# A change to a kernel

A Trainium2 kernel in Tile. Each change is traced through the code before it is run; then its result is given, and at the end why.

## The inputs

From the reference program:

~~~python
D_MODEL = 1024
BATCH = 1
SEQ = 1024
DEPTH = 1
MEM_LEN = 256
SSM_WIDTH = D_MODEL // 2
SSM_GROUP = 16
SSM_GROUPS = SSM_WIDTH // SSM_GROUP
SSM_STATE = 64
SSM_LOG_STEP_MIN = math.log(1e-3)
SSM_LOG_STEP_MAX = math.log(1e-1)
GLA_WIDTH = D_MODEL - SSM_WIDTH
GLA_HEADS = 4
GLA_DV = GLA_WIDTH // GLA_HEADS
GLA_DK = GLA_DV // 2
GLA_KEY_WIDTH = GLA_HEADS * GLA_DK
GLA_GATE_RANK = 16
GLA_TAU = 16.0
GLA_CHUNK = 16
MIX_WIDTH = SSM_WIDTH + GLA_WIDTH
IN_COLS = SSM_WIDTH + 2 * GLA_KEY_WIDTH + 2 * GLA_WIDTH + GLA_GATE_RANK
MEM_HEADS = 4
MEM_HEAD_DIM = D_MODEL // MEM_HEADS
D_FF = 4 * D_MODEL
DN_ALPHA = (2.0 * DEPTH) ** 0.25
DN_BETA = (8.0 * DEPTH) ** -0.25
LN_EPS = 1e-5
kernel_name = "hybrid_s5_gla_memxattn_deepnorm"
~~~

The reference program's inputs, by name, type and shape:

~~~text
x: float32 [1, 1024, 1024]
mem: float32 [1, 256, 1024]
emb_ln_g: float32 [1024]
emb_ln_b: float32 [1024]
mem_ln_g: float32 [1024]
mem_ln_b: float32 [1024]
w_in: float32 [1, 1024, 2064]
ssm_lam_re: float32 [1, 32, 64]
ssm_lam_im: float32 [1, 32, 64]
ssm_log_step: float32 [1, 32]
ssm_b_re: float32 [1, 32, 64, 16]
ssm_b_im: float32 [1, 32, 64, 16]
ssm_c_re: float32 [1, 32, 16, 64]
ssm_c_im: float32 [1, 32, 16, 64]
ssm_d: float32 [1, 32, 16]
w_glu: float32 [1, 512, 512]
b_glu: float32 [1, 512]
w_gate_up: float32 [1, 16, 256]
b_gate: float32 [1, 256]
gla_norm_g: float32 [1, 512]
w_out: float32 [1, 1024, 1024]
ln1_g: float32 [1, 1024]
ln1_b: float32 [1, 1024]
w_mq: float32 [1, 1024, 1024]
w_mkv: float32 [1, 1024, 2048]
w_mo: float32 [1, 1024, 1024]
ln2_g: float32 [1, 1024]
ln2_b: float32 [1, 1024]
w_ff1: float32 [1, 1024, 4096]
w_ff2: float32 [1, 4096, 1024]
ln3_g: float32 [1, 1024]
ln3_b: float32 [1, 1024]
~~~

## The kernel

This version passes the check below. Parts that the changes do not touch are left out, as marked.

~~~python
from contextlib import ExitStack, contextmanager
import concourse.bass as bass
import concourse.tile as tile
from concourse import mybir
from concourse._compat import with_exitstack
F32 = mybir.dt.float32
F32R = mybir.dt.float32r
I32 = mybir.dt.int32
U8 = mybir.dt.uint8
AF = mybir.ActivationFunctionType
ALU = mybir.AluOpType
AX = mybir.AxisListType
PSUM = bass.MemoryType.PSUM
DRAM = bass.MemoryType.DRAM
P = 128
D = 1024
SEQ = 1024
NT = SEQ // P
MEM = 256
NG = 32
NJ = NG // 2
SH = 16
T = 8
EPS = 1e-5
ALPHA = 2.0 ** 0.25
TAU = 16.0
LEVELS = (1, 2, 4, 8, 16, 32, 64)
MAGIC = 12582912.0
FP = 30
FA = 2.6
FB = 4
FT = 4
LIGHT = 191
MT = 64
ML = 15
GE = 2.6
GA = 8.0
MW = 3
MV0 = 3
MO0 = 2
MWR = 4
MWU = 7
MQK = 3
MVV = 11
MW1 = 3
MV1 = 3
MO1 = 3
MQ0 = 255
ON = 206
MWA = 15
LAGO = 3
MWS = 11
MW0 = 13
MD = 255
MU1 = 89
LEADU = 4
EDGE = 8
RE = 160
OE = 16
PP = 0
# ... lines 61 to 68 left out
TE = 1
CM = 255
GLN = 53
KE = 32
GD = (0,)
GB = 5.0
GC = 15
# ... lines 76 to 84 left out
):
    nc = tc.nc
    V = nc.vector
    A = nc.scalar
    G = nc.gpsimd
    PE = nc.tensor
# ... lines 91 to 93 left out
    NGRP = 16
    dram = ctx.enter_context(tc.tile_pool(name="dram", bufs=1, space=DRAM))
    h0_d = dram.tile([SEQ, D], F32, name="h0_d")
    u_d = dram.tile([512, T, P], F32, name="u_d")
    y_d = dram.tile([512, T, P], F32, name="y_d")
    gk_d = dram.tile([P, 2, SEQ], F32, name="gk_d")
    v_d = dram.tile([SEQ, 512], F32, name="v_d")
    sr_d = dram.tile([SEQ, 512], F32, name="sr_d")
    a_d = dram.tile([D, D], F32, name="a_d")
    vw_d = dram.tile([D, D], F32, name="vw_d")
    g_d = dram.tile([7, NGRP, P, 512], F32, name="g_d")
    p1_d = dram.tile([EDGE, P, 512], F32, name="p1_d")
    taps_d = dram.tile([NJ // 2, SH, 2, 2, 2 * P], F32, name="taps_d")
    const = ctx.enter_context(tc.tile_pool(name="const", bufs=1))
    small = ctx.enter_context(tc.tile_pool(name="small", bufs=4))
    rowp = ctx.enter_context(tc.tile_pool(name="rowp", bufs=1))
    rawp = ctx.enter_context(tc.tile_pool(name="rawp", bufs=4))
    wp = ctx.enter_context(tc.tile_pool(name="wp", bufs=5))
    arena = ctx.enter_context(tc.tile_pool(name="arena", bufs=9))
    stage = ctx.enter_context(tc.tile_pool(name="stage", bufs=2))
    psp = ctx.enter_context(tc.tile_pool(name="psp", bufs=2, space=PSUM))
    def slot(name, shape, dtype=F32):
        return arena.tile(shape, dtype, tag="s", name=name)
    def bank(tag="d", shape=(P, 512)):
        return psp.tile(list(shape), F32, tag=tag, bufs={"d": 3, "s": 3, "g": 2}[tag], name="ps_" + tag)
    def traced(e):
        return next(i for i in reversed(nc.cur_bb.bb.instructions) if i.engine == e.engine)
    @contextmanager
    def behind(*ins):
        with ExitStack() as z:
            for i in ins or (traced(V),):
                z.enter_context(tc.issue_after(i))
            yield
    def ts(e, o, i, s1, s2=None, op0=ALU.mult, op1=None):
        if s2 is None:
            e.tensor_scalar(out=o, in0=i, scalar1=s1, scalar2=None, op0=op0)
        else:
            e.tensor_scalar(out=o, in0=i, scalar1=s1, scalar2=s2, op0=op0, op1=op1)
    def tt(e, o, a, b, op):
        e.tensor_tensor(out=o, in0=a, in1=b, op=op)
    def stt(e, o, a, s, b, op0, op1):
        e.scalar_tensor_tensor(out=o, in0=a, scalar=s, in1=b, op0=op0, op1=op1)
    def act(o, i, f=AF.Copy, **kw):
        A.activation(out=o, in_=i, func=f, **kw)
    def split(hi, lo, src, scale=None, e=nc.vector):
        if scale is None:
            act(hi, src)
            tt(e, lo, src, hi.bitcast(F32), ALU.subtract)
        else:
            act(hi, src, scale=scale)
            stt(V, lo, src, scale, hi.bitcast(F32), ALU.mult, ALU.subtract)
    P3 = ((0, 0), (0, 1), (1, 0))
    def mm3(o, lhs, rhs, first, last, more=False):
        for n, (i, j) in enumerate(P3):
            PE.matmul(o, lhs(i), rhs(j), start=first and n == 0, stop=last and n == 2, skip_group_check=more)
    def rsqrt1(y, v, eps, t):
        vh, w = t[:, 0:1], t[:, 1:2]
        ts(V, vh, v, eps, -0.5, ALU.add, ALU.mult)
        ts(V, y.bitcast(I32), vh.bitcast(I32), -0.5, 1597463007.0 - 2.0 ** 30 - 2.0 ** 22, ALU.mult, ALU.add)
        for _ in range(3):
            stt(V, w, y, vh, y, ALU.mult, ALU.mult)
            stt(V, y, w, 1.5, y, ALU.add, ALU.mult)
    def rsqrt_n(y, v, eps, t):
        n = y.shape[1]
        vh, w = t[:, 0:n], t[:, n:2 * n]
        ts(V, vh, v, eps, -0.5, ALU.add, ALU.mult)
        ts(V, y.bitcast(I32), vh.bitcast(I32), -0.5, 1597463007.0 - 2.0 ** 30 - 2.0 ** 22, ALU.mult, ALU.add)
        for _ in range(3):
            tt(V, w, y, y, ALU.mult)
            tt(V, w, w, vh, ALU.mult)
            stt(V, y, w, 1.5, y, ALU.add, ALU.mult)
    ident = const.tile([P, P], F32, name="ident")
    G.memset(ident, 0.0)
    G.affine_select(out=ident, in_=ident, compare_op=ALU.not_equal, fill=1.0, base=0,
                    pattern=[[-1, P]], channel_multiplier=1)
    def eng(bits, i):
        return V if bits >> i & 1 else G
    def weight(src, shape, e=nc.vector, hl=None):
        raw = rawp.tile(shape, F32, tag="raw", name="raw")
        nc.sync.dma_start(out=raw, in_=src)
        if hl is None:
            hl = wp.tile([P, 2] + list(shape[1:]), F32R, tag="w", name="hl")
        split(hl[:, 0], hl[:, 1], raw, e=e)
        return hl
    def wcols(src, k0, c0, e=nc.vector, hl=None):
        return weight(src[k0 * P:(k0 + 2) * P, c0:c0 + 512].rearrange("(k p) n -> p k n", p=P), [P, 2, 512], e, hl)
    def ln_rows(g, b):
        r = rowp.tile([P, 2, D], F32, tag="row", name="row")
        for i, v in enumerate((g, b)):
            if len(v.shape) == 1:
                v = v.rearrange("(o n) -> o n", o=1)
            nc.sync.dma_start(out=r[:, i, :], in_=v.to_broadcast([P, D]))
        return r
    def norm_stats(xt, st=None):
        mv = small.tile([P, 2], F32, tag="mv", name="mv")
        tq = small.tile([P, 4], F32, tag="tq", name="tq")
        half_done = st is not None
        if not half_done:
            st = small.tile([P, 2, 6], F32, tag="st", name="st")
        for i in range(1 if half_done else 0, 2):
            V.bn_stats(out=st[:, i, :], in_=xt[:, i * 512:(i + 1) * 512])
        V.bn_aggr(out=mv, in_=st)
        rsqrt1(tq[:, 0:1], mv[:, 1:2], EPS, tq[:, 1:3])
        return mv, tq
# ... lines 198 to 214 left out
    def transposes(src_ap, dst):
        for b in range(2):
            pt = bank("s", (P, 4, P))
            for j in range(4):
                PE.transpose(pt[:, j, :], src_ap(4 * b + j), ident)
            hi, lo = dst(b)
            split(hi, lo, pt)
    act(small.tile([P, 1], F32, tag="sm2", name="a0"), ident[:, 0:1], AF.Tanh)
    mrow = slot("mrow", [P, 4, D])
    mnT = slot("mnT", [P, 2, 8, MEM], F32R)
    prm_s = slot("prm", [P, 4096])
# ... lines 226 to 254 left out
    lst = const.tile([P, 2], F32, name="lst")
# ... lines 256 to 259 left out
    G.tensor_copy(out=pm[64:80, :].rearrange("j (g p) -> j g p", g=2),
                  in_=lst[64:80, :].unsqueeze(2).to_broadcast([16, 2, 64]))
# ... lines 262 to 266 left out
    def h0(k, hl):
        return h0T[k // 4][hl][:, k % 4, :]
    class Filler:
        def __init__(self, *streams):
            self.streams = list(streams)
        def __iter__(self):
            for z in self.streams:
                yield from z
        def run(self, us=1e9):
            while us > 0 and self.streams:
                c = next(self.streams[0], None)
                if c is None:
                    self.streams.pop(0)
                else:
                    us -= c
    def alternate(*streams):
        streams = [(iter(z), n) for z, n in streams]
        while streams:
            for z in list(streams):
                for _ in range(z[1]):
                    c = next(z[0], None)
                    if c is None:
                        streams.remove(z)
                        break
                    yield c
    def mem_w(c0):
        bits = {0: MW, D: MV0}.get(c0, MV1 if c0 >= D else MW1)
        return [weight(w_mkv[kk * 512:(kk + 1) * 512, c0:c0 + 256].rearrange("(k p) n -> p k n", p=P), [P, 4, 256],
                       eng(bits, kk))
                for kk in range(2)]
    def mem_proj(ws):
        ps = bank("d", (P, 2, MEM))
        for dk in range(2):
            for k in range(8):
                mm3(ps[:, dk, :], lambda i: ws[k // 4][:, i, k % 4, dk * P:(dk + 1) * P],
                    lambda j: mnT[:, j, k, :], k == 0, k == 7)
            yield 2.6
        o = stage.tile([P, 2, 2, MEM], F32R, tag="kv", bufs=1, name="kvT")
        split(o[:, 0], o[:, 1], ps)
        return o
    def mem_load(h):
        ws = mem_w(h * 256)
        raws = []
        for ch in range(2):
            raw = rawp.tile([P, 4, 256], F32, tag="raw", name="wq")
            nc.sync.dma_start(out=raw, in_=w_mq[ch * 512:(ch + 1) * 512, h * 256:(h + 1) * 256]
                              .rearrange("(k p) n -> p k n", p=P))
            raws.append(raw)
        return ws, raws
    def mem_wqT(raw, tag):
        wq = wp.tile([P, 2, 2, 512], F32R, tag="w", name="wqT")
        for dk in range(2):
            ps = bank(tag, (P, 4, P))
            for ck in range(4):
                PE.transpose(ps[:, ck, :], raw[:, ck, dk * P:(dk + 1) * P], ident)
            split(wq[:, 0, dk, :], wq[:, 1, dk, :], ps.rearrange("p a c -> p (a c)"))
        return wq
    def mem_stream(heads, tag, room=None):
        nxt = mem_load(heads[0])
        yield 0
        for h in heads:
# ... lines 328 to 334 left out
            for r0 in range(0, D, 256):
# ... lines 336 to 341 left out
                st = stage.tile([P, 2, MEM], F32, tag="rt", bufs=3, name="ast")
# ... lines 343 to 352 left out
            for n in range(2):
                for mt in range(2):
# ... lines 355 to 359 left out
                    st = (prm_s[:, z:z + 512] if room is not None and z
                          else stage.tile([P, 512], F32, tag="rt", bufs=3, name="vst"))
# ... lines 362 to 365 left out
    def z_block(w, tok, t, epi):
        po = bank()
        for k in range(8):
            mm3(po, lambda i: tok(h0(k, i), t), lambda j: w[k // 2][:, j, k % 2, :], k == 0, k == 7)
        epi(t, po)
    def z_tm(w, tok, epi):
        for t in range(NT):
            z_block(w, tok, t, epi)
    def tok_block(ap, t):
        return ap[:, t * P:(t + 1) * P]
    def tok_stride(ap, t):
        return ap.rearrange("p (c t) -> p t c", t=T)[:, t, :]
    def load_x(tk):
        nc.sync.dma_start(out=xs[tk // 4][:, tk % 4, :], in_=x[tk * P:(tk + 1) * P, :])
# ... lines 380 to 395 left out
    def r_epi(t, po):
        th_ = stage.tile([P, 512], F32, tag="rt", bufs=3, name="rt")
        act(th_, po, AF.Tanh, scale=0.5)
        if srs:
            srs.pop()()
        stt(V, th_, th_, 1.0, po, ALU.add, ALU.mult)
        tt(eng(RE, t), th_, th_, ng, ALU.mult)
        srs.append(lambda: nc.scalar.dma_start(out=sr_d[t * P:(t + 1) * P, :], in_=th_))
    def embed(tk):
        xt = xs[tk // 4][:, tk % 4, :]
        layer_norm(xt, rows, LIGHT >> tk & 1)
        transposes(lambda k: xt[:, k * P:(k + 1) * P],
                   lambda b: tuple(h0T[b][hl][:, :, tk * P:(tk + 1) * P] for hl in range(2)))
        nc.scalar.dma_start(out=h0_d[tk * P:(tk + 1) * P, :], in_=xt)
    bglu = const.tile([P, 4], F32, name="bglu")
    bgate = const.tile([P, 2], F32, name="bgate")
    for tk in range(3):
        embed(tk)
        load_x(tk + 4)
        if tk == PP:
            pps = bank("g")
            PE.transpose(pps[:, 0:P], pm, ident)
            act(prm_s[:, 0:96], pps[:, 0:96])
            act(bglu, pps[:, 96:100], scale=0.5)
            act(bgate, pps[:, 100:102])
            cps = bank("g", (P, 2, 4, 64))
            for ri in range(2):
                for i in range(4):
                    for g in range(2):
                        PE.matmul(cps[64 * g:64 * g + 64, ri, i, :], cn[:, ri, i, :],
                                  ident.rearrange("p (j g h) -> p g j h", g=2, h=SH)[:, g], start=True, stop=True)
            act(prm_s[:, 2432:2944], cps.rearrange("p r i n -> p (r i n)"))
        if tk:
            z_block(wr, tok_block, tk - 1, r_epi)
    scr = prm_s[:, 0:1024].rearrange("p (a j) -> p a j", j=NJ)
    scr_n = [0]
    def pt(n=1):
        i = scr_n[0]
        scr_n[0] += n
        return scr[:, i, :] if n == 1 else scr[:, i:i + n, :]
    e = V
    prm = pt(6)
    lr, li, ls = prm[:, 0, :], prm[:, 2, :], prm[:, 4, :]
    cst = prm_s[:, 2432:2944]
    for tk in range(3, NT):
        embed(tk)
        if tk == 3:
            load_x(7)
        z_block(wr, tok_block, tk - 1, r_epi)
    wup = [prm_s[0:32, z:z + P] for z in (2304, 3968)]
    for a in range(2):
        for r in range(2):
            nc.sync.dma_start(out=wup[a][16 * r:16 * r + 16, :], in_=w_gate_up[:, a * P:(a + 1) * P])
    wg_raw = prm_s[:, 1664:1792].rearrange("p (k n) -> p k n", n=16)
    nc.sync.dma_start(out=wg_raw, in_=w_in[:, 2048:2064].rearrange("(k p) n -> p k n", p=P))
    wg = stage.tile([P, 8, 32], F32R, tag="cn", bufs=1, name="wg")
    split(wg[:, :, 0:16], wg[:, :, 16:32], wg_raw)
    glr = [prm_s[0:32, z:z + 512] for z in (1792, 3456)]
    for th in range(2):
        po = bank()
# ... lines 456 to 460 left out
    z_block(wr, tok_block, NT - 1, r_epi)
    wu = [wcols(w_in, 2 * kp, 0, eng(MWU, kp)) for kp in range(4)]
    split_u = traced(V)
    srs.pop()()
    def gate(th, a):
        po = bank("s")
        PE.matmul(po, wup[a], glr[th], start=True, stop=True)
        t1, t2 = (stage.tile([P, 512], F32, tag="rt", bufs=3, name="gst") for _ in range(2))
        act(t1, po, AF.Abs, bias=bgate[:, a:a + 1])
        act(t1, t1, AF.Exp, scale=-1.0)
        act(t1, t1, AF.Ln, bias=1.0)
        ts(V, t2, po, bgate[:, a:a + 1], 0.0, ALU.add, ALU.min)
        tt(V, t2, t2, t1, ALU.subtract)
        nc.sync.dma_start(out=gk_d[:, a, th * 512:(th + 1) * 512], in_=t2)
    gates = [(th, a) for th in range(2) for a in range(2)]
    par = rowp.tile([P, 2352], F32, tag="row", name="par")
    par_n = [0]
    def keep(*dims):
        n = 1
        for d in dims:
            n *= d
        o = par_n[0]
        par_n[0] += n
        names = "abcd"[:len(dims)]
        return par[:, o:o + n].rearrange("p (" + " ".join(names) + ") -> p " + " ".join(names),
                                         **dict(zip(names, dims)))
    C2 = keep(2, NJ, SH)
    V.tensor_copy(C2.rearrange("p r j h -> p (r j h)"), cst)
    Dt, ED = pt(), keep(NJ, SH)
    for gl in range(2):
        pr_ = slice(64 * gl, 64 * gl + SH)
        nc.sync.dma_start(out=Dt[pr_], in_=ssm_d[0].rearrange("(j g) h -> g h j", g=2)[gl])
        tt(G, ED[pr_], ident[pr_, pr_].unsqueeze(1).to_broadcast([SH, NJ, SH]),
           Dt[pr_].unsqueeze(2).to_broadcast([SH, NJ, SH]), ALU.mult)
    LOG2E, LN2H, LN2L = 1.4426950408889634, 0.693359375, -2.12194440e-4
    etmp = [pt() for _ in range(6)]
    def exp_parts(z):
        zc, n, r, em, sc, kk = etmp
        ex, ex1 = pt(), pt()
        ts(e, zc, z, 88.0, -90.0, ALU.min, ALU.max)
        ts(e, n, zc, LOG2E, MAGIC, ALU.mult, ALU.add)
        ts(e, n, n, MAGIC, op0=ALU.subtract)
        stt(e, r, n, -LN2H, zc, ALU.mult, ALU.add)
        stt(e, r, n, -LN2L, r, ALU.mult, ALU.add)
        ts(e, em, r, 1.0 / 5040)
        for c in (1.0 / 720, 1.0 / 120, 1.0 / 24, 1.0 / 6, 0.5, 1.0):
            stt(e, em, em, c, r, ALU.add, ALU.mult)
        ts(e, kk, n, 127.0, 0.0, ALU.add, ALU.max)
        ts(e, sc.bitcast(I32), kk, 8388608.0)
        stt(e, ex, em, 1.0, sc, ALU.add, ALU.mult)
        tt(e, em, em, sc, ALU.mult)
        stt(e, ex1, sc, -1.0, em, ALU.add, ALU.add)
        return ex, ex1
    def cmul(e, o_re, o_im, a_re, a_im, b_re, b_im, t):
        tt(e, o_re, a_re, b_re, ALU.mult)
        tt(e, t, a_im, b_im, ALU.mult)
        tt(e, o_re, o_re, t, ALU.subtract)
        tt(e, o_im, a_re, b_im, ALU.mult)
        tt(e, t, a_im, b_re, ALU.mult)
        tt(e, o_im, o_im, t, ALU.add)
    step, _ = exp_parts(ls)
    zre, zim = pt(), pt()
    tt(e, zre, lr, step, ALU.mult)
    tt(e, zim, li, step, ALU.mult)
    mag, mag1 = exp_parts(zre)
    kk, hh, x2, sn, cm1, cs = (pt() for _ in range(6))
    ts(e, kk, zim, 0.15915494309189535, MAGIC, ALU.mult, ALU.add)
    ts(e, kk, kk, MAGIC, op0=ALU.subtract)
    src = zim
    for c in (6.28125, 0.0019350051879882812, 3.0199159819e-07):
        stt(e, hh, kk, -c, src, ALU.mult, ALU.add)
        src = hh
    ts(e, hh, hh, 0.5)
    tt(e, x2, hh, hh, ALU.mult)
    f = [1.0]
    for i in range(1, 18):
        f.append(f[-1] * i)
    ts(e, sn, x2, -1.0 / f[15])
    for i, sg in ((13, 1), (11, -1), (9, 1), (7, -1), (5, 1), (3, -1)):
        stt(e, sn, sn, sg / f[i], x2, ALU.add, ALU.mult)
    stt(e, sn, sn, 1.0, hh, ALU.add, ALU.mult)
    ts(e, cs, x2, 1.0 / f[16])
    for i, sg in ((14, -1), (12, 1), (10, -1), (8, 1), (6, -1), (4, 1), (2, -1)):
        stt(e, cs, cs, sg / f[i], x2, ALU.add, ALU.mult)
    ts(e, cs, cs, 1.0, op0=ALU.add)
    stt(e, cm1, sn, -2.0, sn, ALU.mult, ALU.mult)
    stt(e, sn, sn, 2.0, cs, ALU.mult, ALU.mult)
    ts(e, cs, cm1, 1.0, op0=ALU.add)
    pw = keep(2, 9, NJ)
    tw = pt(4)
    G.memset(pw[:, 0, 0, :], 1.0)
    G.memset(pw[:, 1, 0, :], 0.0)
    tt(e, pw[:, 0, 1, :], mag, cs, ALU.mult)
    tt(e, pw[:, 1, 1, :], mag, sn, ALU.mult)
    n = 1
    while n < 8:
        bc = [pw[:, r, n, :].unsqueeze(1).to_broadcast([P, n, NJ]) for r in range(2)]
        cmul(e, pw[:, 0, n + 1:2 * n + 1, :], pw[:, 1, n + 1:2 * n + 1, :],
             pw[:, 0, 1:n + 1, :], pw[:, 1, 1:n + 1, :], bc[0], bc[1], tw[:, 0:n, :])
        n *= 2
    m8 = keep(NJ)
    tt(e, m8, mag, mag, ALU.mult)
    tt(e, m8, m8, m8, ALU.mult)
    tt(e, m8, m8, m8, ALU.mult)
    pr, pi_ = cs, sn
    for i in range(3):
        o = (pt(), pt())
        cmul(e, o[0], o[1], pr, pi_, pr, pi_, tw[:, 0, :])
        pr, pi_ = o
    E0 = keep(2, 16, NJ)
    E1 = keep(2, 8, NJ)
    te = pt(8)
    for Et, cnt in ((E0, 16), (E1, 8)):
        G.memset(Et[:, 0, 0, :], 1.0)
        G.memset(Et[:, 1, 0, :], 0.0)
        n = 1
        while n < cnt:
            bc = [z.unsqueeze(1).to_broadcast([P, n, NJ]) for z in (pr, pi_)]
            cmul(e, Et[:, 0, n:2 * n, :], Et[:, 1, n:2 * n, :], Et[:, 0, 0:n, :], Et[:, 1, 0:n, :],
                 bc[0], bc[1], te[:, 0:n, :])
            o = (pt(), pt())
            cmul(e, o[0], o[1], pr, pi_, pr, pi_, tw[:, 0, :])
            pr, pi_ = o
            n *= 2
    order = ExitStack()
    order.enter_context(behind(split_u))
    nre, den, fre, fim = (pt() for _ in range(4))
    tt(e, nre, mag1, cs, ALU.mult)
    tt(e, nre, nre, cm1, ALU.add)
    tt(e, den, lr, lr, ALU.mult)
    tt(e, fre, li, li, ALU.mult)
    tt(e, den, den, fre, ALU.add)
    V.reciprocal(den, den)
    aim = pw[:, 1, 1, :]
    tt(e, fre, nre, lr, ALU.mult)
    tt(e, hh, aim, li, ALU.mult)
    tt(e, fre, fre, hh, ALU.add)
    tt(e, fre, fre, den, ALU.mult)
    tt(e, fim, aim, lr, ALU.mult)
    tt(e, hh, nre, li, ALU.mult)
    tt(e, fim, fim, hh, ALU.subtract)
    tt(e, fim, fim, den, ALU.mult)
    Bb = keep(2, NJ, SH)
    b2 = prm_s[:, 1024:1792].rearrange("p (r j h) -> p r j h", r=3, j=NJ)
    for ri, b in enumerate((ssm_b_re, ssm_b_im)):
        nc.sync.dma_start(out=b2[:, ri], in_=b[0].rearrange("(j g) p h -> (g p) j h", g=2))
    cmul(G, Bb[:, 0], Bb[:, 1], b2[:, 0], b2[:, 1], fre.unsqueeze(2).to_broadcast([P, NJ, SH]),
         fim.unsqueeze(2).to_broadcast([P, NJ, SH]), b2[:, 2])
    mask = const.tile([P, 5, 64], U8, name="mask")
    mk = prm_s[:, 0:5 * P].rearrange("p (a t) -> p a t", a=5)
    ii, jj, xf, gt, ge = (mk[:, i, :] for i in range(5))
    ii, jj = ii.bitcast(I32), jj.bitcast(I32)
    G.iota(ii, pattern=[[1, P]], base=0, channel_multiplier=0)
    G.iota(jj, pattern=[[0, P]], base=0, channel_multiplier=1)
    tt(V, gt, ii, jj, ALU.is_gt)
    tt(V, ii, ii, jj, ALU.bitwise_xor)
    tt(V, xf, ii, gt, ALU.mult)
    def right(ap, s, two):
        return ap.rearrange("p (n w s) -> p n w s", w=2, s=s)[:, :, two, :]
    for li, s in enumerate(LEVELS[:5]):
        ts(V, ge, xf, float(s), op0=ALU.is_ge)
        stt(V, mask[:, li, :].rearrange("p (n s) -> p n s", s=s), right(xf, s, 1), float(2 * s),
            right(ge, s, 1), ALU.is_lt, ALU.mult)
    NB = 2
    class Batch:
        def __init__(self, bt):
            self.bt = bt
            sa = slot("s5", [P, 4096])
            def region(o, pat, **kw):
                n = 1
                for v in kw.values():
                    n *= v
                return sa[:, o:o + n].rearrange(pat, **kw)
            self.uT = region(0, "p (g c) -> p g c", g=2 * NB, c=P)
            self.Mt = region(512, "p (g j n) -> p g j n", j=NB, g=2, n=P)
            self.Wt = region(1024, "p (r j n) -> p r j n", r=2, j=NB, n=P)
            self.wtmp = region(1536, "p (r j n) -> p r j n", r=2, j=NB, n=P)
            self.S = region(1024, "p (r j c) -> p r j c", r=2, j=NB, c=P)
            self.rot = region(2048, "p (r j c) -> p r j c", r=2, j=NB, c=P)
            self.rs = region(2560, "p (r j c) -> p r j c", r=2, j=NB, c=P)
            self.Vt = region(3072, "p (r j t h) -> p r j t h", r=2, j=NB, t=9, h=SH)
            self.tmp = region(3648, "p (j c) -> p j c", j=NB, c=P)
            self.tmp9 = region(0, "p (r j t h) -> p r j t h", r=2, j=NB, t=9, h=SH)
    rows2 = [slice(0, 64), slice(64, 128)]
    def s5_t0(b):
        j0 = b.bt * NB
        js = slice(j0, j0 + NB)
        def outer(e, o, w, a, m, shape, signs):
            shape = [P] + shape
            for r in range(2):
                for q in range(2):
                    tt(e, (o, w)[r][:, q], a(q ^ r).to_broadcast(shape), m(r).to_broadcast(shape), ALU.mult)
            for q in range(2):
                if signs[q]:
                    tt(e, o[:, q], o[:, q], w[:, q], signs[q])
                else:
                    stt(e, o[:, q], o[:, q], -1.0, w[:, q], ALU.mult, ALU.subtract)
        outer(V, b.Vt, b.tmp9, lambda q: C2[:, q, js, :].unsqueeze(2),
              lambda r: pw[:, r, :, js].rearrange("p t j -> p j t").unsqueeze(3), [NB, 9, SH], (ALU.subtract, None))
        w_, t_ = (z.rearrange("p r j (t h) -> p r j t h", t=T) for z in (b.wtmp, b.rs))
        outer(V, w_, t_, lambda q: Bb[:, q, js, :].unsqueeze(2),
              lambda r: pw[:, r, 0:8, js].rearrange("p t j -> p j t")[:, :, ::-1].unsqueeze(3), [NB, T, SH],
              (ALU.subtract, ALU.add))
        w_, t_ = (z.rearrange("p r j (a b) -> p r j a b", a=8) for z in (b.rot, b.S))
        outer(eng(CM, b.bt), w_, t_, lambda q: E0[:, q, :, js].rearrange("p a j -> p j a").unsqueeze(2),
              lambda r: E1[:, r, :, js].rearrange("p a j -> p j a").unsqueeze(3), [NB, 8, 16], (ALU.subtract, ALU.add))
    def s5_t1(b):
        wps = bank("g", (P, 2 * NB, P))
        for r in range(2):
            for j in range(NB):
                PE.transpose(wps[:, r * NB + j, :], b.wtmp[:, r, j, :], ident)
        act(b.Wt.rearrange("p r j n -> p (r j n)"), wps.rearrange("p a n -> p (a n)"))
    def s5_t2(b):
        j0 = b.bt * NB
        taps = b.rs.rearrange("p r j c -> p (r j c)").rearrange("p (j n) -> p j n", j=NB)
        G.memset(taps[0:80, :, 0:P], 0.0)
        tps = [bank("g", (P, NB, P)) for _ in range(2)]
        prs = [slice(64 * gl, 64 * gl + SH) for gl in range(2)]
        for j in range(NB):
            for r in range(2):
# ... lines 681 to 683 left out
        for pr_, z in zip(prs, tps):
            act(taps[pr_, :, P + SH:2 * P], z[pr_, :, SH:P])
            tt(V, taps[pr_, :, P:P + SH], z[pr_, :, 0:SH], ED[pr_, j0:j0 + NB], ALU.add)
        td = taps_d[b.bt]
        for gl in range(2):
            nc.sync.dma_start(out=td[:, gl], in_=taps[64 * gl:64 * gl + SH])
# ... lines 690 to 692 left out
    def s5_m1(b):
        for g in range(2 * NB):
            r0 = (2 * b.bt * NB + g) * SH
            nc.sync.dma_start(out=b.uT[:, g, :], in_=u_d[r0:r0 + SH].rearrange("h t c -> t h c"))
    def s5_m2(b):
        js = slice(b.bt * NB, b.bt * NB + NB)
        rs, rot, tmp, S_, w_ = b.rs, b.rot, b.tmp, b.S, b.wtmp
        bps = bank("s", (P, 2, NB, P))
        for j in range(NB):
            for gl in range(2):
                for r in range(2):
                    PE.matmul(bps[gl * 64:gl * 64 + 64, r, j, :], b.Wt[:, r, j, gl * 64:gl * 64 + 64],
                              b.uT[:, 2 * j + gl, :], start=True, stop=True)
        ro = [rot[:, r].unsqueeze(1).to_broadcast([P, 2, NB, P]) for r in range(2)]
        tt(V, rs, bps, ro[0], ALU.mult)
        tt(V, w_, bps[:, ::-1], ro[1], ALU.mult)
        tt(V, rs[:, 0], rs[:, 0], w_[:, 0], ALU.add)
        tt(V, rs[:, 1], rs[:, 1], w_[:, 1], ALU.subtract)
        act(tmp, m8[:, js].unsqueeze(2).to_broadcast([P, NB, P]))
        G.memset(tmp[:, :, 0:1], 0.0)
        for r in range(2):
# ... lines 714 to 718 left out
        tt(V, S_[:, :, :, 1:P], rs[:, :, :, 0:P - 1], ro[0], ALU.mult)
        tt(V, w_[:, :, :, 1:P], rs[:, ::-1, :, 0:P - 1], ro[1], ALU.mult)
        for r in range(2):
            tt(V, S_[:, r, :, 1:P], S_[:, r, :, 1:P], w_[:, r, :, 1:P], (ALU.subtract, ALU.add)[r])
    def s5_m3(b):
        gl1 = b.rs.rearrange("p r j c -> p (r j) c").rearrange("p (j g) c -> p j g c", g=2)
        ys = [bank("s", (P, NB, P)) for _ in range(2)]
        for j in range(NB):
            for gl in range(2):
                PE.matmul(ys[gl][:, j, :], b.Mt[:, gl, j, :], b.uT[:, 2 * j + gl, :], start=True, stop=False)
            for r in range(2):
                for gl in range(2):
                    PE.matmul(ys[gl][:, j, :], b.Vt[rows2[gl], r, j, 1:9, :].rearrange("p t h -> p (t h)"),
                              b.S[rows2[gl], r, j, :], start=False, stop=r == 1)
        for gl, yps in enumerate(ys):
            y_ = gl1[:, :, gl, :]
            act(y_, yps, AF.Square, scale=0.21145921592587034)
# ... lines 736 to 739 left out
        for g in range(2 * NB):
            r0 = (2 * b.bt * NB + g) * SH
            nc.sync.dma_start(out=y_d[r0:r0 + SH].rearrange("h t c -> t h c"), in_=gl1[:, g, :])
    NBT = NJ // NB
    bat = {}
    def s5(stage_, i):
        if i < NBT:
            if stage_ is s5_t0:
                bat[i] = Batch(i)
            stage_(bat[i])
    s5(s5_t0, 0)
    order.close()
    qk = slot("qk", [P, 4, SEQ])
    G.memset(qk[:, 0, 0:1], 0.0)
    def z_fm(w, fo, th):
        po = bank()
        for k in range(8):
            mm3(po, lambda i: w[k // 2][:, i, k % 2, fo * P:(fo + 1) * P],
                lambda j: h0(k, j)[:, th * 512:(th + 1) * 512], k == 0, k == 7)
        return po
    wgl = []
    def z_stream():
        wqk = []
        for fo in range(4):
            us = stage.tile([P, T, P], F32, tag="kv", bufs=1, name="us")
# ... lines 765 to 782 left out
        for t in range(NT):
# ... lines 784 to 788 left out
            vs = stage.tile([P, 512], F32, tag="rt", bufs=3, name="vs")
# ... lines 790 to 820 left out
    dc, o = {}, 0
    for s in LEVELS + (P,):
        w = 2 * SEQ // s
        dc[s] = g1[:, o:o + w].rearrange("p (a t) -> p a t", a=2)
        o += w
    dc_all = g1[:, 0:o]
    nc.sync.dma_start(out=dc[1], in_=gk_d)
    for s in LEVELS:
        pair = dc[s].rearrange("p a (n w) -> p a n w", w=2)
        tt(V, dc[2 * s], pair[:, :, :, 0], pair[:, :, :, 1], ALU.add)
    act(dc_all, dc_all, AF.Exp, scale=1.0 / TAU)
    dcl = const.tile([P, 2, NT], F32, name="dcl")
    G.tensor_copy(out=dcl, in_=dc[P])
# ... lines 834 to 838 left out
        def __init__(self, name):
            self.t, self.name = {}, name
        def __call__(self, kh, th):
            if (kh, th) not in self.t:
                self.t[kh, th] = slot(f"{self.name}{kh}{th}", [P, 2, 4, 512], F32R)
            return self.t[kh, th]
        def lhs(self, k, i, t):
            return self(k // 4, t // 4)[:, i, k % 4, (t % 4) * P:(t % 4 + 1) * P]
        def rhs(self, k, j, th):
            return self(k // 4, th)[:, j, k % 4, :]
        def dst(self, t):
            return lambda b: tuple(self(b, t // 4)[:, hl, :, (t % 4) * P:(t % 4 + 1) * P] for hl in range(2))
    ya = Act("y")
    def y_split(th, k):
        hi, lo = (ya(0, th)[:, i, k, :].rearrange("p (c t) -> p c t", t=T) for i in range(2))
        with behind(traced(V), traced(A)):
            split(hi, lo, Y0[:, k, :].rearrange("p (t c) -> p c t", t=T)[:, th * 64:(th + 1) * 64, :], scale=0.25)
    R = []
    def res(t):
        return R[t // 4][:, t % 4, :]
    def load_res(th):
        R.append(slot(f"R{th}", [P, 4, D]))
        for t in range(4 * th, 4 * th + 4):
            nc.sync.dma_start(out=res(t), in_=h0_d[t * P:(t + 1) * P, :])
    ys = []
    def next_y():
        if ys:
            y_split(*ys.pop(0))
    def glu_stream():
# ... lines 868 to 874 left out
        for fo in range(4):
            for th in range(2):
                cs_ = slice(th * 512, (th + 1) * 512)
                po = bank()
                for k in range(4):
# ... lines 880 to 887 left out
    def out_stream():
        while ys:
            next_y()
        load_res(1)
# ... lines 892 to 905 left out
    Q = g2.rearrange("p (a h t) -> p a h t", a=2, h=2)
    K = qk[:, 2:4, :]
    Am = g3.rearrange("p (c h t) -> p c h t", c=8, h=4)
    S = stage.tile([P, 2, P], F32, tag="cn", bufs=1, name="S")
# ... lines 910 to 912 left out
    hrow = [slice(0, 64), slice(64, 128)]
    def pick(ap, s, two):
        return ap.rearrange("p a (n w s) -> p a n w s", w=2, s=s)[:, :, :, two, :]
    def scores(c, s, po):
        for a in range(2):
            xr = Q[:, a, :, c * P:(c + 1) * P].rearrange("p h (n w s) -> p h n w s", w=2, s=s)[:, :, :, 1, :]
            PE.matmul(po[:, 2 * a:2 * a + 2], K[:, a, c * P:(c + 1) * P], xr, start=True, stop=True)
    prod = y1f[:, 0:2048].rearrange("p (a t) -> p a t", a=2)
    ones2 = const.tile([P, 4], F32, name="ones2")
# ... lines 922 to 926 left out
    def diagonal(hb):
# ... lines 928 to 937 left out
        dg = small.tile([P, 16], F32, tag="dg", bufs=2, name="dg")
        V.tensor_copy(dg, po.rearrange("p c a h -> p (c a h)"))
        tt((G, V)[hb], Am[:, 4 * hb:4 * hb + 4].rearrange("p c h t -> p (c h) t"),
           ident.unsqueeze(1).to_broadcast([P, 16, P]), dg.unsqueeze(2).to_broadcast([P, 16, P]), ALU.mult)
    def level(hb, li, s):
        if s == 64:
            ps = bank("g", (P, 2, 4, 64))
# ... lines 945 to 976 left out
    for li, s in enumerate(LEVELS):
# ... lines 978 to 983 left out
    def gla_load(tk):
        nc.sync.dma_start(out=v_[tk % 2], in_=v_d[tk * P:(tk + 1) * P, :])
        nc.sync.dma_start(out=sr_[tk % 2], in_=sr_d[tk * P:(tk + 1) * P, :])
    def gla_keys(tk):
        kp_ = bank("s", (P, 2, P))
        for a in range(2):
            PE.transpose(kp_[:, a, :], K[:, a, tk * P:(tk + 1) * P], ident)
        act(K[:, :, tk * P:(tk + 1) * P], kp_)
    def gla_chunk(tk):
# ... lines 993 to 1009 left out
        sq = small.tile([P, 12], F32, tag="sq", name="sq")
# ... lines 1011 to 1026 left out
    def gla_out(tk):
        yp = bank("s", (P, 4, P))
        for h in range(4):
            PE.transpose(yp[:, h, :], Am[:, tk, h, :], ident)
        split(*ya.dst(tk)(1), yp)
    late = []
    def flush(keep=0):
        while len(late) > keep:
            late.pop(0)()
    def block(a, w, ks, n, t, epi, lag):
        po = bank()
        for k in ks:
            mm3(po, lambda i: a.lhs(k, i, t), lambda j: w[(k - ks[0]) // 2][:, j, k % 2, :], k == ks[0], k == ks[-1])
        flush(lag - 1)
        epi(n, t, po)
    def dense(a, wsrc, epi, lag, room=(), ahead=None):
        for n in range(2):
            w = [wcols(wsrc, 2 * kp, n * 512, eng(MD, 4 * n + kp), room[kp] if n == 0 and kp < len(room) else None)
                 for kp in range(4)]
            if n and ahead:
                ahead()
            for t in range(NT):
                block(a, w, range(8), n, t, epi, lag)
    def post_norm(put, rows, scale=ALPHA, ahead=False):
        half = stage.tile([P, NT, 2, 6], F32, tag="cn", bufs=1, name="half") if ahead else None
# ... lines 1052 to 1088 left out
    def softmax_epi(n, t, po):
        sm = small.tile([P, 3, 2], F32, tag="sm", name="sm")
        V.reduce_max(out=sm[:, 0, :], in_=po.rearrange("p (h m) -> p h m", h=2), axis=AX.X)
        ts(V, sm[:, 0, :], sm[:, 0, :], -1.0 / 16.0)
        pr_ = stage.tile([P, 2, MEM], F32, tag="rt", bufs=3, name="prob")
# ... lines 1094 to 1098 left out
        def tail():
            pt_ = bank("s", (P, 4, P))
            for b in range(4):
                PE.transpose(pt_[:, b, :], pr_[:, b // 2, (b % 2) * P:(b % 2 + 1) * P], ident)
            hi, lo = pa.dst(t)(n)
            split(hi, lo, pt_)
# ... lines 1105 to 1108 left out
    def xpart(n):
        if n not in xp:
            xp[n] = slot("x" + n, [P, 2, 4, 512], F32R)
        return xp[n]
    def x_cut(n, m, src, e=nc.vector):
        split(xpart(n)[:, 0, :, m * P:(m + 1) * P], xpart(n)[:, 1, :, m * P:(m + 1) * P], src, e=e)
    def x_tile(t):
# ... lines 1116 to 1118 left out
        def turn(src):
            pt = bank("s", (P, 4, P))
            for j in range(4):
                PE.transpose(pt[:, j, :], src[:, j * P:(j + 1) * P], ident)
            return pt
# ... lines 1124 to 1127 left out
        d1, d3, d2 = (stage.tile([P, 512], F32, tag="rt", bufs=3, name="xd") for _ in range(3))
# ... lines 1129 to 1141 left out
    UP = (("a11", "b11", "g", True), ("a12", "b21", "g", False), ("s1", "t1", "s", True), ("s3", "t3", "d", False),
# ... lines 1143 to 1149 left out
    def w1_load(j):
        if j in w1r or j >= len(segs):
            return
        (g, ks), w1r[j] = segs[j], {}
        if len(ks) == 5:
            nc.sync.dma_start(out=pr1[:, g % 4], in_=p1_d[g])
        for f_ in range(1 if len(ks) == 2 else 2):
            raw = rawp.tile([P, 8, P], F32, tag="raw", name="raw")
            nc.sync.dma_start(out=raw, in_=w_ff1[:, (2 * g + f_) * P:(2 * g + f_ + 1) * P].rearrange("(k p) n -> p k n", p=P))
            for kh in range(2):
                w1r[j]["a%d%d" % (f_ + 1, kh + 1)] = raw[:, 4 * kh:4 * kh + 4, :].rearrange("p k n -> p (k n)")
# ... lines 1161 to 1175 left out
    def up_first():
        z = wp.tile([P, 2, 2, 512], F32R, tag="w", name="w1q")
        upq.extend(z[:, i] for i in range(2))
        w1_load(0)
        w1_load(1)
        for u in ups[:2]:
            w1_prep(*u)
    dense(pa, vw_d, post_norm(lambda t: x_tile(t) if t < 4 else None, ln_rows(ln2_g, ln2_b), ahead=True), LAG3, ahead=up_first)
    flush()
    for _ in range(2):
        z = wp.tile([P, 2, 2, 512], F32R, tag="w", name="w1q")
        upq += [z[:, i] for i in range(2)]
    wr_, hb_ = (wp.tile([P, 4, 512], F32, tag="w", name=n) for n in ("w1s", "hid"))
    hk_ = stage.tile([P, 2, 512], F32, tag="kv", bufs=1, name="hid")
    pr1 = rowp.tile([P, 4, 512], F32, tag="row", name="pr")
# ... lines 1191 to 1193 left out
    def hid_block():
        nblk[0] += 1
        return blocks[(nblk[0] - 1) % len(blocks)]
    DOWN = ("a11", "a12", "s4", "s1", "s2", "s3", "a22")
    hid = {}
    def hid_store(g, n):
        nc.sync.dma_start(out=g_d[DOWN.index(n), g], in_=hid[g][n])
    def relu2(o, i):
        act(o, i, AF.Relu)
        act(o, o, AF.Square)
# ... lines 1204 to 1255 left out
    NP = NGRP // 2
    NS = 7 * NP
# ... lines 1258 to 1261 left out
    def half(n, gp):
        return res_b[n][gp // 4][:, 2 * (gp % 4):2 * (gp % 4) + 2, :]
    def resident(n, gp):
        if gp % 4 == 0:
            res_b[n].append(slot(n, [P, 8, 512]))
        f_, c = {"t": (0, 0), "b12": (0, 1), "b22": (1, 1)}[n]
        nc.sync.dma_start(out=half(n, gp), in_=w2[f_][:, 2 * gp:2 * gp + 2, c * 512:(c + 1) * 512])
    def down_load(s):
        k, gp = divmod(s, NP)
        ar[s] = rawp.tile([P, 2, 512], F32, tag="raw", name="ha")
# ... lines 1272 to 1276 left out
        if k in (1, 4):
            b21[s] = rawp.tile([P, 2, 512], F32, tag="raw", name="b21")
# ... lines 1279 to 1281 left out
    def halves(hi, lo, src, e=nc.vector):
        act(hi, src)
        tt(e, lo, src, hi.bitcast(F32), ALU.subtract)
# ... lines 1285 to 1292 left out
        t_, b12, b22 = (lambda n=n: half(n, gp) for n in ("t", "b12", "b22"))
# ... lines 1294 to 1308 left out
    def quarter(q, m):
        return res(4 * q[0] + m)[:, q[1] * 512:(q[1] + 1) * 512]
# ... lines 1311 to 1332 left out
    def stats(t, n, nw=512):
        if t not in sts:
            sts[t] = small.tile([P, D // nw, 6], F32, tag="st" if nw == 512 else "st4", name="st")
        for i in range(512 // nw):
            j = n * 512 // nw + i
            V.bn_stats(out=sts[t][:, j, :], in_=res(t)[:, j * nw:(j + 1) * nw])
    def last_stats(ts_):
        n = len(ts_)
        mv = small.tile([P, 16], F32, tag="dg", bufs=2, name="mvn")[:, 0:8].rearrange("p (t c) -> p t c", c=2)
        tq = small.tile([P, 12], F32, tag="sq", name="tqn")
# ... lines 1343 to 1354 left out
    def last_norm(t, mean, rstd):
        for n in range(2):
            c = slice(n * 512, (n + 1) * 512)
            r, g_, b_ = res(t)[:, c], rows3[:, 0, c], rows3[:, 1, c]
            stt(V, r, r, mean, g_, ALU.subtract, ALU.mult)
            if t == NT - 1:
                stt(V, r, r, rstd, b_, ALU.mult, ALU.add)
            else:
                act(r, r, scale=rstd)
                tt(G, r, r, b_, ALU.add)
            nc.sync.dma_start(out=out[t * P:(t + 1) * P, c], in_=r)
    first = []
    def half_stats(m):
        with behind():
            for n in range(2):
                stats(m, n)
            if m == 3:
                first.extend(last_stats(range(4)))
    def norm_half():
        with behind():
            last_norm(*first.pop(0))
    nl, npr = [0], [0]
    def down_ahead(load, prep):
        while nl[0] < min(load, NS):
            down_load(nl[0])
            nl[0] += 1
        while npr[0] < min(prep, NS):
            down_prep(npr[0])
            npr[0] += 1
    edge_cells = []
    def more_cells(n):
        z = slot("cell", [P, 2, 2, 2, 512], F32R)
        more = [z[:, i] for i in range(n)]
        cells.extend(more)
        return more
    def down_first():
        more_cells(2)
        edge_cells.extend(more_cells(2))
        down_ahead(2, 2)
    nw_ = 2
    for i, (j, g, k) in enumerate(ups):
# ... lines 1396 to 1399 left out
        if i == 2 * EDGE:
            blocks += [stage.tile([P, 512], F32, tag="rt", bufs=3, name="hid") for _ in range(3)]
# ... lines 1402 to 1406 left out
    for _ in range(5):
        cells.append(wp.tile([P, 2, 2, 512], F32R, tag="w", name="cell"))
    us_ = [stage.tile([P, 512], F32, tag="rt", bufs=3, name="u") for _ in range(3)]
    us_.append(stage.tile([P, 512], F32, tag="kv", bufs=1, name="u"))
    rows3 = ln_rows(ln3_g, ln3_b)
    def steps(s, banks):
        k, gp = divmod(s, NP)
        a = ac[s]
        for g in range(2):
            b = (bc_[s] if k < 6 else last_b[gp // 2][:, gp % 2])[:, :, g]
            for m, c, w, po in banks:
                mm3(po, lambda i: a[:, i, g, m * P:(m + 1) * P], lambda j: b[:, j, c:c + w],
                    gp == 0 and g == 0, gp == NP - 1 and g == 1)
# ... lines 1420 to 1435 left out
    def last_half(m):
        nw = 256 if m == 3 else 512
        stats(4 + m, 1, nw)
# ... lines 1439 to 1457 left out
_INS = ['x', 'mem', 'emb_ln_g', 'emb_ln_b', 'mem_ln_g', 'mem_ln_b', 'w_in', 'ssm_lam_re', 'ssm_lam_im',
# ... lines 1459 to 1461 left out
_OUTS = [((1, 1024, 1024), 'float32')]
def kernel(**inputs):
# ... lines 1464 to 1470 left out
    for name in _INS:
# ... lines 1472 to 1475 left out
        args.append(nc.dram_tensor(f"in_{name}_dram", a.shape, _mybir.dt.from_np(a.dtype), kind="ExternalInput").ap())
    for i, (shape, dtype) in enumerate(_OUTS):
        dt = _mybir.dt.from_np(_np.dtype(dtype))
        args.append(nc.dram_tensor(f"out_{i}_dram", shape, dt, kind="ExternalOutput").ap())
# ... lines 1480 to 1485 left out
~~~

## The check

Each version is built for the chip and then run in the instruction-level simulator with its race detector on. The run must end, and the outputs must be finite and agree with the reference within bounds. A version can fail by a data race, a semaphore race, a deadlock, NaN or inf, wrong values, a read of memory that it has not written, or a refusal by the build. The simulator fills memory that was never written with NaN and refuses most reads of bytes that still belong to an earlier tile. Tile gives a tile its slot at its first write; tiles of one tag take their slots in the order in which the code first writes them, while other ready work may be reordered; a deadlock over slots is found when the kernel is built. The race detector takes semaphore waits and drains, with what follows from them, as order. Queue order serves between TensorE's matmuls and transposes, except in the row-tile case below; on another engine it does not order a compute instruction's write after an earlier compute instruction's read, whatever the distance. It also counts as data races, when nothing orders them, two engines on one PSUM bank and 32-partition quadrant, reads included; two matmuls from different row tiles of one tiling mode into one bank and quadrant; and two Pool instructions in which different Q7 cores both read or both write the same 16 partitions, the cores being counted from each operand's start partition. A wait on an engine's compute instruction covers its earlier compute instructions. Most reads of SBUF or PSUM bytes last written under another tensor's name are refused, padding included.

## Change 1, to the kernel above

~~~diff
--- before.py
+++ after.py
@@ -30,16 +30,16 @@
 FA = 2.6
 FB = 4
 FT = 4
-LIGHT = 191
+LIGHT = 0
 MT = 64
 ML = 15
 GE = 2.6
 GA = 8.0
 MW = 3
 MV0 = 3
-MO0 = 2
-MWR = 4
-MWU = 7
+MO0 = 3
+MWR = 15
+MWU = 15
 MQK = 3
 MVV = 11
 MW1 = 3
@@ -558,30 +558,6 @@
         cmul(e, pw[:, 0, n + 1:2 * n + 1, :], pw[:, 1, n + 1:2 * n + 1, :],
              pw[:, 0, 1:n + 1, :], pw[:, 1, 1:n + 1, :], bc[0], bc[1], tw[:, 0:n, :])
         n *= 2
-    m8 = keep(NJ)
-    tt(e, m8, mag, mag, ALU.mult)
-    tt(e, m8, m8, m8, ALU.mult)
-    tt(e, m8, m8, m8, ALU.mult)
-    pr, pi_ = cs, sn
-    for i in range(3):
-        o = (pt(), pt())
-        cmul(e, o[0], o[1], pr, pi_, pr, pi_, tw[:, 0, :])
-        pr, pi_ = o
-    E0 = keep(2, 16, NJ)
-    E1 = keep(2, 8, NJ)
-    te = pt(8)
-    for Et, cnt in ((E0, 16), (E1, 8)):
-        G.memset(Et[:, 0, 0, :], 1.0)
-        G.memset(Et[:, 1, 0, :], 0.0)
-        n = 1
-        while n < cnt:
-            bc = [z.unsqueeze(1).to_broadcast([P, n, NJ]) for z in (pr, pi_)]
-            cmul(e, Et[:, 0, n:2 * n, :], Et[:, 1, n:2 * n, :], Et[:, 0, 0:n, :], Et[:, 1, 0:n, :],
-                 bc[0], bc[1], te[:, 0:n, :])
-            o = (pt(), pt())
-            cmul(e, o[0], o[1], pr, pi_, pr, pi_, tw[:, 0, :])
-            pr, pi_ = o
-            n *= 2
     order = ExitStack()
     order.enter_context(behind(split_u))
     nre, den, fre, fim = (pt() for _ in range(4))
@@ -639,29 +615,34 @@
             self.rot = region(2048, "p (r j c) -> p r j c", r=2, j=NB, c=P)
             self.rs = region(2560, "p (r j c) -> p r j c", r=2, j=NB, c=P)
             self.Vt = region(3072, "p (r j t h) -> p r j t h", r=2, j=NB, t=9, h=SH)
+            self.rt = region(512, "p (r j c) -> p r j c", r=2, j=NB, c=P)
             self.tmp = region(3648, "p (j c) -> p j c", j=NB, c=P)
             self.tmp9 = region(0, "p (r j t h) -> p r j t h", r=2, j=NB, t=9, h=SH)
     rows2 = [slice(0, 64), slice(64, 128)]
+    def outer(e, o, w, a, m, shape, signs):
+        shape = [P] + shape
+        for r in range(2):
+            for q in range(2):
+                tt(e, (o, w)[r][:, q], a(q ^ r).to_broadcast(shape), m(r).to_broadcast(shape), ALU.mult)
+        for q in range(2):
+            if signs[q]:
+                tt(e, o[:, q], o[:, q], w[:, q], signs[q])
+            else:
+                stt(e, o[:, q], o[:, q], -1.0, w[:, q], ALU.mult, ALU.subtract)
     def s5_t0(b):
         j0 = b.bt * NB
         js = slice(j0, j0 + NB)
-        def outer(e, o, w, a, m, shape, signs):
-            shape = [P] + shape
-            for r in range(2):
-                for q in range(2):
-                    tt(e, (o, w)[r][:, q], a(q ^ r).to_broadcast(shape), m(r).to_broadcast(shape), ALU.mult)
-            for q in range(2):
-                if signs[q]:
-                    tt(e, o[:, q], o[:, q], w[:, q], signs[q])
-                else:
-                    stt(e, o[:, q], o[:, q], -1.0, w[:, q], ALU.mult, ALU.subtract)
         outer(V, b.Vt, b.tmp9, lambda q: C2[:, q, js, :].unsqueeze(2),
               lambda r: pw[:, r, :, js].rearrange("p t j -> p j t").unsqueeze(3), [NB, 9, SH], (ALU.subtract, None))
         w_, t_ = (z.rearrange("p r j (t h) -> p r j t h", t=T) for z in (b.wtmp, b.rs))
         outer(V, w_, t_, lambda q: Bb[:, q, js, :].unsqueeze(2),
               lambda r: pw[:, r, 0:8, js].rearrange("p t j -> p j t")[:, :, ::-1].unsqueeze(3), [NB, T, SH],
               (ALU.subtract, ALU.add))
-        w_, t_ = (z.rearrange("p r j (a b) -> p r j a b", a=8) for z in (b.rot, b.S))
+        if b.bt:
+            s5_r0(b)
+    def s5_r0(b):
+        js = slice(b.bt * NB, b.bt * NB + NB)
+        w_, t_ = (z.rearrange("p r j (a b) -> p r j a b", a=8) for z in (b.rot, b.rt))
         outer(eng(CM, b.bt), w_, t_, lambda q: E0[:, q, :, js].rearrange("p a j -> p j a").unsqueeze(2),
               lambda r: E1[:, r, :, js].rearrange("p a j -> p j a").unsqueeze(3), [NB, 8, 16], (ALU.subtract, ALU.add))
     def s5_t1(b):
@@ -748,6 +729,31 @@
                 bat[i] = Batch(i)
             stage_(bat[i])
     s5(s5_t0, 0)
+    m8 = keep(NJ)
+    tt(e, m8, mag, mag, ALU.mult)
+    tt(e, m8, m8, m8, ALU.mult)
+    tt(e, m8, m8, m8, ALU.mult)
+    pr, pi_ = cs, sn
+    for i in range(3):
+        o = (pt(), pt())
+        cmul(e, o[0], o[1], pr, pi_, pr, pi_, tw[:, 0, :])
+        pr, pi_ = o
+    E0 = keep(2, 16, NJ)
+    E1 = keep(2, 8, NJ)
+    te = pt(8)
+    for Et, cnt in ((E0, 16), (E1, 8)):
+        G.memset(Et[:, 0, 0, :], 1.0)
+        G.memset(Et[:, 1, 0, :], 0.0)
+        n = 1
+        while n < cnt:
+            bc = [z.unsqueeze(1).to_broadcast([P, n, NJ]) for z in (pr, pi_)]
+            cmul(e, Et[:, 0, n:2 * n, :], Et[:, 1, n:2 * n, :], Et[:, 0, 0:n, :], Et[:, 1, 0:n, :],
+                 bc[0], bc[1], te[:, 0:n, :])
+            o = (pt(), pt())
+            cmul(e, o[0], o[1], pr, pi_, pr, pi_, tw[:, 0, :])
+            pr, pi_ = o
+            n *= 2
+    s5_r0(bat[0])
     order.close()
     qk = slot("qk", [P, 4, SEQ])
     G.memset(qk[:, 0, 0:1], 0.0)
~~~

### Trace

1. The diff, hunk by hunk.
   - Constants: LIGHT 191 to 0, MO0 2 to 3, MWR 4 to 15, MWU 7 to 15. They select V or G for subtractions and a flag in `layer_norm`.
   - The block making `m8`, `E0`, `E1`, `te` (tile `par`, scratch `pt()` in `prm_s[:, 0:1024]`) leaves its place after `pw`.
   - `Batch` gains `rt`, columns 512:1024 of the arena tile `s5`.
   - `outer` moves out of `s5_t0`. The rotation part becomes `s5_r0`, with `b.rt` as work area instead of `b.S`. `s5_t0` calls it only for `b.bt` nonzero.
   - The removed block reappears after `s5(s5_t0, 0)`, followed by `s5_r0(bat[0])`, still inside `order`.

2. Constants. `eng(bits, i)` returns V or G. In `split` the subtraction reads `src` and `hi`, and for `weight` these are the SBUF tiles `raw` and `hl`; V may read both. MWU 15 puts all four `wu` subtractions on V, so `split_u = traced(V)` is the kp=3 one instead of kp=2. It precedes every instruction in the `order` block, so the NoSync edges point backwards and make no cycle. The body of `layer_norm` and the uses of MWR and MO0 are left out.

3. Space in `par` (2352 columns). Old order: C2 512, ED 256, pw 288, m8 16, E0 512, E1 256, Bb 512, sum 2352. In the new order Bb comes before m8, E0 and E1; the sum is again 2352. The last view ends exactly at the tile's end, so nothing is out of bounds.

4. Space in `scr` (64 slots of 16 columns). `prm` takes 0-5, `Dt` 6, `etmp` 7-12, the first `exp_parts` 13-14, `zre, zim` 15-16, the second `exp_parts` 17-18, so `mag` is slot 17 and `mag1` 18. Then `kk, hh, x2, sn, cm1, cs` are 19 to 24, so `sn` is 22 and `cs` 24. `tw` is 25-28. Now `nre, den, fre, fim` are 29-32, and the moved block takes 3·2 + 8 + 4·2 + 3·2 = 28 slots, 33 to 60. The total of 61 fits in 64.

5. Python names in the moved block. `s5_r0` is called from `s5_t0` only when bt is not 0, and batch 0 runs before `E0` exists but skips it. `s5_r0(bat[0])` follows the definitions. `li` was rebound by the mask loop to an integer, but the block does not use it. `cs`, `sn`, `mag`, `tw` are not rebound between. Names resolve.

6. The `rt` region. Columns 512:1024 coincide with `Mt`, and with the tail 512:576 of `tmp9`. For batch 0, `tmp9` is read by `outer` into `Vt` before `s5_r0` writes `rt`, and Tile tracks accesses of one tile, so the WAR is ordered. The write into `Mt` belongs to lines left out of `s5_t2`. `outer` writes both q halves of `w` before reading them, so `rt` is initialised under its own tile name.

7. Who holds the bytes of `mag`, `cs`, `sn` when the moved block reads them? Between the old and the new place lie the mask lines: `mk = prm_s[:, 0:5 * P]`, thus columns 0:640, with `ii` 0:128, `jj` 128:256, `xf` 256:384, `gt` 384:512, `ge` 512:640. The scratch slots lie in the same columns: `mag` = 17·16 = 272:288, inside `xf`; `sn` = 352:368, inside `xf` (t = 96..111); `cs` = 384:400, inside `gt` (t = 0..15). The lines `tt(V, gt, ii, jj, ALU.is_gt)` and `tt(V, xf, ii, gt, ALU.mult)` write them before the moved block in code order. Tile sees one tile `prm`, so it orders the later reads after these writes. No refusal follows, since the tile is the same. The moved block therefore reads mask scratch instead of the S5 parameters, on every schedule.

8. The values, for partition p = 0, j = 0. `gt[0, 0]` = (0 > 0) = 0, and `xf[0, 96]` = 96 xor 0 = 96 times 1. So `pr = cs` = 0 and `pi_ = sn` = 96. The three squarings: (0, 96) to (-9216, 0) to (8.49e7, 0) to (7.2e15, 0). In the `E0` loop n = 1 multiplies by 7.2e15 and squares to 5.2e31. At n = 2, E0 entries are multiplied by 5.2e31; entry 3 reaches 3.7e47, past the fp32 maximum of 3.4e38, hence inf. The squaring also gives inf with an imaginary part of 0. At n = 4, `cmul` forms inf times 0, which is NaN. A middle column, j = 1, has (1, 97), whose products overflow with both signs and give inf minus inf. `m8` stays finite: `xf[0, 16]` = 16 gives 16^8.

9. Does the NaN reach the result? `s5_r0(bat[0])` multiplies `E0` by `E1` into `rot`, and batches 1 to 7 do the same through `s5_t0`. In `s5_m2`, `tt(V, rs, bps, ro[0], ALU.mult)` takes `rot`; `S` enters the matmuls of `s5_m3` that sum over state rows, so NaN from rows such as partition 0 spreads to `ys`, then to `y_d`. It happens even before any output is stored.

10. Other overlaps. `fre`, `fim` at columns 496:528 lie in `gt` and `ge`, but the Pool `cmul` reads them before the mask lines in code order, and Tile orders the V writes behind them. The moved scratch 528:976 touches `ge` only after the mask has been written. `wg_raw` and `glr` lie from column 1664 on and are not touched.

11. Weighing. No race, build or slot fault shows in the printed lines. The clobbered `mag`, `cs` and `sn` are certain on every schedule, and overflow of the powers turns them into inf and NaN rather than mild errors. The forecast is a run that meets NaN or inf on the way to the output.

Verdict before the run: it produces NaN or inf (chance of passing: 3 in 100).

### Result

The version produced NaN or inf.

~~~text
NonfiniteError: par_1089 has 1392 nonfinite elements, 33.984375%
~~~

## Trying a fix

Steps 7 and 8 found it: mask scratch overwrites `mag`, `sn` and `cs`. The message's `par_1089` fits `E0` in `par`: 1392 of 4096 elements, and the n = 2 products write 128·2·16 = 4096. Moving `mk` to columns 1024:1664 spares all three inputs and keeps the new order.

~~~diff
--- before.py
+++ after.py
@@ -584,5 +584,5 @@
          fim.unsqueeze(2).to_broadcast([P, NJ, SH]), b2[:, 2])
     mask = const.tile([P, 5, 64], U8, name="mask")
-    mk = prm_s[:, 0:5 * P].rearrange("p (a t) -> p a t", a=5)
+    mk = prm_s[:, 1024:1024 + 5 * P].rearrange("p (a t) -> p a t", a=5)
     ii, jj, xf, gt, ge = (mk[:, i, :] for i in range(5))
     ii, jj = ii.bitcast(I32), jj.bitcast(I32)
~~~

The five mask planes take 640 columns, 1024:1664, clear of the 61 scratch slots, which end at 976. They reuse the space of `b2`, whose last printed reader is the Pool `cmul` traced before them; both lie in tile `prm`, so Tile orders the overwrite. `cs`, `sn` and `mag` then survive to the moved block. The remaining risk is a left-out user of these columns or a second fault, such as in the `LIGHT` path; a pass is likely. Chance of passing: 88 in 100.

The patched version passed the check.

The run confirms that the version with the mask planes at 1024:1664 passes; it was not run on a chip. The patch cures the fault, and neither the moved block nor the constants of the change are taken back. What it gives up is the separation of `mk` from `b2`: the first `iota` now waits for the Pool `cmul` that reads those columns. No other printed place needs the same repair.

## Why change 1 failed

The rule comes from the code: slots of `pt()` and views of `prm_s` share columns, and a later write replaces the value there, however well Tile orders the accesses. Before the change, code order protected these lines: the block that builds `m8`, `E0` and `E1` stood ahead of the mask lines, so its reads came first. The faulty accesses are ordered, so a chip would compute the same bad powers (not run).

The trace in hindsight. Step 7 decided it, from the slot numbers of step 4, and step 8 followed the values to the overflow. Step 9, on the spread into `ys`, lies beyond where the failing run stopped, and like steps 2 and 6 it touches left-out lines; the result neither needs nor tests it. The patched version leaves the constants, the `rt` region and the `par` order as the failing one had them, which settles those doubts for the check.

To carry over. When a block is moved later within hand-carved scratch, list the columns of every value it still reads and of every scratch view written between the old and new place; Tile orders such accesses but does not preserve overwritten values.
